# A change to a kernel

A Trainium2 kernel in Tile. Each change is traced through the code before it is run; then its result is given, and at the end why.

## The inputs

From the reference program:

~~~python
D_MODEL = 2048
BATCH = 1
SEQ = 256
DEPTH = 2
N_A_LAYERS = DEPTH // 2
N_B_LAYERS = DEPTH - N_A_LAYERS
RMS_EPS = 1e-6
ROPE_BASE = 10000.0
RET_HEADS = 8
RET_QK_DIM = D_MODEL // RET_HEADS
RET_V_DIM = 2 * D_MODEL // RET_HEADS
RET_CHUNK = 128
MLA_HEADS = D_MODEL // 128
MLA_NOPE_DIM = 128
MLA_ROPE_DIM = 64
MLA_V_DIM = 128
MLA_KV_RANK = 512
MLA_Q_RANK = 3 * MLA_KV_RANK
ATTN_BLOCK = 128
D_FF = 4 * D_MODEL
kernel_name = "yoco_retention_mla_hybrid"
_drawn_inputs = setup_inputs
def setup_inputs(seed: int = 0) -> dict:
    key = jax.random.key(seed)
    ks = jax.random.split(key, 24)
    f32 = jnp.float32
    out_gain = (2.0 * DEPTH) ** -0.5
    def w(k, shape, fan_in, gain=1.0):
        return jax.random.normal(k, shape, f32) * (gain * fan_in ** -0.5)
    def g(k, shape):
        return 1.0 + 0.02 * jax.random.normal(k, shape, f32)
    nA, nB = N_A_LAYERS, N_B_LAYERS
    ret_in_width = 2 * RET_HEADS * RET_QK_DIM + 2 * RET_HEADS * RET_V_DIM
    x = jax.random.normal(ks[0], (BATCH, SEQ, D_MODEL), f32)
    offset = jax.random.randint(ks[1], (BATCH, 1), 0, 1024, dtype=jnp.int32)
    positions = offset + jnp.arange(SEQ, dtype=jnp.int32)[None, :]
    return {
        "x": x,
        "positions": positions,
        "norm_mix": g(ks[2], (DEPTH, D_MODEL)),
        "norm_mlp": g(ks[3], (DEPTH, D_MODEL)),
        "ret_w_in": w(ks[4], (nA, D_MODEL, ret_in_width), D_MODEL),
        "ret_w_out": w(ks[5], (nA, RET_HEADS * RET_V_DIM, D_MODEL), RET_HEADS * RET_V_DIM, out_gain),
        "kv_norm_in": g(ks[6], (D_MODEL,)),
        "mla_w_kv_down": w(ks[7], (D_MODEL, MLA_KV_RANK + MLA_ROPE_DIM), D_MODEL),
        "mla_kv_norm": g(ks[8], (MLA_KV_RANK,)),
        "mla_w_kv_up": w(ks[9], (MLA_KV_RANK, MLA_HEADS * (MLA_NOPE_DIM + MLA_V_DIM)), MLA_KV_RANK),
        "mla_k_nope_norm": g(ks[10], (MLA_NOPE_DIM,)),
        "mla_k_pe_norm": g(ks[11], (MLA_ROPE_DIM,)),
        "mla_w_dq": w(ks[12], (nB, D_MODEL, MLA_Q_RANK), D_MODEL),
        "mla_q_norm": g(ks[13], (nB, MLA_Q_RANK)),
        "mla_w_uq": w(ks[14], (nB, MLA_Q_RANK, MLA_HEADS * (MLA_NOPE_DIM + MLA_ROPE_DIM)), MLA_Q_RANK),
        "mla_q_nope_norm": g(ks[15], (nB, MLA_NOPE_DIM)),
        "mla_q_pe_norm": g(ks[16], (nB, MLA_ROPE_DIM)),
        "mla_w_o": w(ks[17], (nB, MLA_HEADS * MLA_V_DIM, D_MODEL), MLA_HEADS * MLA_V_DIM, out_gain),
        "mlp_w1": w(ks[18], (DEPTH, D_MODEL, D_FF), D_MODEL),
        "mlp_w2": w(ks[19], (DEPTH, D_FF, D_MODEL), D_FF, out_gain),
    }
def setup_inputs(seed=0):
    import zlib
    import numpy as np
    out = dict(_drawn_inputs(seed))
    spreads = {}
    factors = {'norm_mix': 4.4,
     'norm_mlp': 3.551,
     'kv_norm_in': 8.0,
     'mla_kv_norm': 8.0,
     'mla_k_nope_norm': 8.0,
     'mla_k_pe_norm': 8.0,
     'mla_q_norm': 8.0,
     'mla_q_nope_norm': 8.0,
     'mla_q_pe_norm': 8.0}
    for name, (base, spread) in spreads.items():
        noise = np.random.default_rng([zlib.crc32(name.encode()), seed]).standard_normal(out[name].shape)
        drawn = base * np.exp(spread * noise) if base else spread * noise
        out[name] = jnp.asarray(drawn.astype(out[name].dtype))
    for name, factor in factors.items():
        out[name] = (out[name] * factor).astype(out[name].dtype)
    return out
~~~

## The kernel

This version passes the check below.

~~~python
import math
from contextlib import ExitStack
import numpy as np
import concourse.bass as bass
import concourse.tile as tile
from concourse import mybir
from concourse._compat import with_exitstack
F32 = mybir.dt.float32
F32R = mybir.dt.float32r
BF16 = mybir.dt.bfloat16
I32 = mybir.dt.int32
AF = mybir.ActivationFunctionType
ALU = mybir.AluOpType
AX = mybir.AxisListType
PSUM = bass.MemoryType.PSUM
P = 128
NT = 2
S = NT * P
D = 2048
KD = D // P
NB = 4
FF = 4 * D
EPS = 1e-6
RH, RDK, RDV = 8, 256, 512
MH, NOPE, ROPE, MV, KVR, QR = 16, 128, 64, 128, 512, 1536
KV_NBS, Q_NB = (320, 256), 384
GROUPS = (6, 5, 5)
PI = math.pi
G_MIX0, G_MLP0, G_KV, G_MIX1, G_MLP1 = 0, 16, 32, 48, 64
G_CKV, G_CQ, G_KN, G_QN, G_ALL = 80, 84, 96, 97, 98
C_INVR, C_INVM, C_MASK, C_ID, C_ALL = 0, 128, 160, 544, 672
MAGIC = 1.5 * 2.0**23
MAGIC_HI = 1.5 * 2.0**35
def _pi_parts():
    two_pi = 2 * PI
    c1 = round(two_pi * 2**9) / 2**9
    c2 = round((two_pi - c1) * 2**23) / 2**23
    return c1, c2, two_pi - c1 - c2
@with_exitstack
def yoco(ctx: ExitStack, tc: tile.TileContext, a):
    nc = tc.nc
    pool = ctx.enter_context(tc.tile_pool(name="sb", bufs=1))
    psum = ctx.enter_context(tc.tile_pool(name="ps", bufs=1, space=PSUM))
    def f2k(shape, name, dtype=F32):
        return pool.tile([P, *shape], dtype, tag="f2k", bufs=14, name=name)
    def small(w, name):
        return pool.tile([P, w], F32, tag="small", bufs=40, name=name)
    def shaped(t, shape):
        v = t[:, : math.prod(shape)]
        return v.rearrange("p (a b) -> p a b", a=shape[0]) if len(shape) == 2 else v
    def bank(tag, shape, name):
        t = psum.tile([P, 512], F32, tag=tag, bufs=4 if tag == "acc" else 2, name=name)
        return shaped(t, shape)
    def two_banks(name):
        return psum.tile([P, 2, 512], F32, tag="at", bufs=1, name=name)
    def act_tile(name, dtype=F32R):
        return pool.tile([P, 2, 2, S], dtype, tag="act", bufs=20, name=name)
    queue = []
    clock = [0]
    def later(n, fn):
        queue.append((clock[0] + n, len(queue), fn))
    def run_first():
        i = min(range(len(queue)), key=lambda i: queue[i][:2])
        due, _, fn = queue.pop(i)
        fn()
    def tick():
        clock[0] += 1
        while queue and min(q[0] for q in queue) <= clock[0]:
            run_first()
    def need(items, n):
        while len(items) < n:
            run_first()
    gains = pool.tile([P, G_ALL], F32, name="gains")
    cst = pool.tile([P, C_ALL], F32, name="cst")
    pos_i = pool.tile([P, NT], I32, name="pos_i")
    gpe = pool.tile([P, 2 * ROPE], F32, name="gpe")
    nc.scalar.dma_start(gains, a["gains"])
    ident = cst[:, C_ID : C_ID + P]
    mask = cst[:, C_MASK : C_MASK + 3 * P]
    neg_half = pool.tile([P, 16], F32, name="neg_half")
    nc.gpsimd.memset(neg_half, -0.5)
    warm = small(1, "warm")
    nc.scalar.copy(warm, neg_half[:, 0:1])
    x = [[pool.tile([P, 512], F32, name=f"x_{t}_{b}") for b in range(NB)] for t in range(NT)]
    def gain(col):
        return gains[:, col : col + 1]
    def rstd(total, n, w, name):
        m = small(w, f"{name}_m")
        nc.gpsimd.tensor_scalar(m, total, 1.0 / n, EPS, op0=ALU.mult, op1=ALU.add)
        r = small(w, f"{name}_r")
        nc.gpsimd.tensor_tensor(r, m, neg_half[:, :w], op=ALU.pow)
        return r
    def square_sum(src, acc, name):
        junk = pool.tile([P, 512], BF16, tag="junk", bufs=2, name=f"{name}_sq")
        nc.scalar.activation(junk[:, : src.free_size()], src, AF.Square, accum_out=acc)
    def split(h, l, src, scale=None):
        if scale is None:
            nc.scalar.copy(h, src)
            nc.vector.tensor_tensor(l, src, h.bitcast(F32), op=ALU.subtract)
        else:
            nc.scalar.activation(h, src, AF.Copy, scale=scale)
            nc.vector.scalar_tensor_tensor(
                l, src, scale, h.bitcast(F32), op0=ALU.mult, op1=ALU.subtract
            )
    def split_act(v, src, scales=(None, None)):
        if scales == (None, None):
            split(v[:, :, 0], v[:, :, 1], src)
        else:
            for j in range(2):
                split(v[:, j, 0], v[:, j, 1], src[:, j], scales[j])
    def transposed(srcs, name):
        tp = bank("tp", [2, S], name)
        for j in range(2):
            for t in range(NT):
                nc.tensor.transpose(tp[:, j, t * P : (t + 1) * P], srcs(t, j), ident)
        return tp
    def stream(w, chunk, cols, name, use, done=None, before=None):
        raw = pool.tile([P, 2048], F32, tag="raw", bufs=3, name=f"{name}_raw")
        if before is None:
            nc.sync.dma_start(raw[:, :cols], w[chunk])
        n = cols // 2
        for half in range(2):
            src = raw[:, half * n : (half + 1) * n]
            if before is not None:
                nc.sync.dma_start(src, w[chunk][:, half * n : (half + 1) * n])
                before(half)
            wh = pool.tile([P, 1024], F32R, tag="wh", bufs=5, name=f"{name}_wh{half}")
            wl = pool.tile([P, 1024], F32R, tag="wl", bufs=5, name=f"{name}_wl{half}")
            split(wh[:, :n], wl[:, :n], src)
            use(half, wh, wl)
        if done is not None:
            queue.append((clock[0] + 1, -1, done))
        tick()
    def piece(w, chunk, acc, act, g, nk, nb, name, before=None, done=None):
        if before is None:
            need(act, 2 * g + 2)
        def use(half, wh, wl):
            for j in range(2):
                k = g * 4 + half * 2 + j
                rh, rl = (v[:, j * nb : (j + 1) * nb] for v in (wh, wl))
                for t in range(NT):
                    ah, al = (act[k // 2][:, j, i, t * P : (t + 1) * P] for i in range(2))
                    nc.tensor.matmul(acc[t], ah, rh, start=k == 0, stop=False)
                    nc.tensor.matmul(acc[t], ah, rl, start=False, stop=False)
                    nc.tensor.matmul(acc[t], al, rh, start=False, stop=k == nk - 1)
        stream(
            w, chunk, 4 * nb, f"{name}{g}", use, done and (lambda: done(acc)),
            before and (lambda half: before(2 * g + half)),
        )
    def gemm_t(w, chunk0, act, nk, name, done):
        acc = accs(512, name)
        n = nk // 8
        for g in range(n):
            need(act, 4 * g + 4)
            def use(half, wh, wl):
                for j in range(4):
                    k = g * 8 + half * 4 + j
                    a = act[k // 2][:, k % 2]
                    for f in range(2):
                        cols = slice(j * 256 + f * P, j * 256 + (f + 1) * P)
                        def low():
                            nc.tensor.matmul(acc[f][:, 0:S], wl[:, cols], a[:, 0], start=False, stop=False)
                        if k > 0:
                            low()
                        nc.tensor.matmul(
                            acc[f], wh[:, cols], a.rearrange("p i s -> p (i s)"), start=k == 0, stop=k == nk - 1
                        )
                        if k == 0:
                            low()
            stream(w, chunk0 + g, 2048, f"{name}{g}", use, (lambda: done(acc)) if g == n - 1 else None)
    def accs(nb, name):
        return [bank("acc", [nb], f"{name}_acc{t}") for t in range(NT)]
    def gemm(w, chunk0, act, nk, nb, name, done, before=None):
        acc = accs(nb, name)
        n = nk // 4
        for g in range(n - 1):
            piece(w, chunk0 + g, acc, act, g, nk, nb, name, before)
        last_piece(w, chunk0, acc, act, nk, nb, name, done, before)
    def last_piece(w, chunk0, acc, act, nk, nb, name, done, before=None):
        g = nk // 4 - 1
        piece(w, chunk0 + g, acc, act, g, nk, nb, name, before, done)
    def gemm_blocks(w, chunk_of, act, nk, name, done):
        n = nk // 4
        first = [accs(512, f"{name}{b}") for b in range(2)]
        for b in range(2):
            for g in range(n - 1):
                piece(w, chunk_of(b) + g, first[b], act, g, nk, 512, f"{name}{b}")
        for b in range(2):
            last_piece(w, chunk_of(b), first[b], act, nk, 512, f"{name}{b}", lambda acc, b=b: done(b, acc))
        for b in range(2, NB):
            gemm(w, chunk_of(b), act, nk, 512, f"{name}{b}", lambda acc, b=b: done(b, acc))
    def x_block_t(b, g0s, outs, name):
        for k2 in range(2):
            tp = transposed(
                lambda t, j: x[t][b][:, (2 * k2 + j) * P : (2 * k2 + j + 1) * P], f"{name}_tp{b}{k2}"
            )
            for g0, out in zip(g0s, outs):
                v = act_tile(f"{name}{g0}_{b}{k2}")
                split_act(v, tp, [gain(g0 + b * 4 + k2 * 2 + j) for j in range(2)])
                out.append(v)
    def x_rstd(ss, name):
        r = []
        for t in range(NT):
            tot = small(1, f"{name}_tot{t}")
            nc.vector.reduce_sum(tot, ss[t], axis=AX.X)
            r.append(rstd(tot, D, 1, f"{name}{t}"))
        return r
    def add_to_x(acc, b, ss, name, scales=None):
        for t in range(NT):
            if scales is None:
                nc.vector.tensor_tensor(x[t][b], acc[t], x[t][b], op=ALU.add)
            else:
                nc.vector.scalar_tensor_tensor(x[t][b], acc[t], scales[t], x[t][b], op0=ALU.mult, op1=ALU.add)
            if ss is not None:
                square_sum(x[t][b], ss[t][:, b : b + 1], f"{name}_{t}{b}")
    def into_next(ss, g0s, outs, r, name):
        def done(b, acc, scales=None):
            add_to_x(acc, b, ss, name, scales)
            later(1, lambda: x_block_t(b, g0s, outs, name))
            if b == NB - 1:
                r.extend(x_rstd(ss, name))
        return done
    c1, c2, c3 = _pi_parts()
    pos_f = pool.tile([P, NT], F32, name="pos_f")
    def sincos(inv, w, name):
        n = NT * w
        ang = f2k([NT, w], f"{name}_ang")
        for t in range(NT):
            nc.vector.tensor_scalar(ang[:, t], inv, pos_f[:, t : t + 1], None, op0=ALU.mult)
        flat = ang.rearrange("p t w -> p (t w)")
        k = f2k([2, n], f"{name}_k")
        for i in range(2):
            nc.vector.tensor_scalar(k[:, i], flat, 1 / (2 * PI), 0.25 * i, op0=ALU.mult, op1=ALU.add)
        nc.vector.tensor_scalar(k, k, MAGIC, -MAGIC, op0=ALU.add, op1=ALU.add)
        kh = f2k([2, n], f"{name}_kh")
        nc.vector.tensor_scalar(kh, k, MAGIC_HI, -MAGIC_HI, op0=ALU.add, op1=ALU.add)
        kl = f2k([2, n], f"{name}_kl")
        nc.vector.tensor_tensor(kl, k, kh, op=ALU.subtract)
        r = f2k([2, n], f"{name}_rr")
        both = flat.unsqueeze(1).to_broadcast([P, 2, n])
        nc.vector.scalar_tensor_tensor(r, kh, -c1, both, op0=ALU.mult, op1=ALU.add)
        for kk, c in ((kl, c1), (kh, c2), (kl, c2), (k, c3)):
            nc.vector.scalar_tensor_tensor(r, kk, -c, r, op0=ALU.mult, op1=ALU.add)
        nc.vector.tensor_scalar(r[:, 1], r[:, 1], PI / 2, None, op0=ALU.add)
        nc.vector.tensor_scalar(k, r, 1 / (2 * PI), MAGIC, op0=ALU.mult, op1=ALU.add)
        nc.vector.tensor_scalar(k, k, -MAGIC, None, op0=ALU.add)
        for c in (c1, c2 + c3):
            nc.vector.scalar_tensor_tensor(r, k, -c, r, op0=ALU.mult, op1=ALU.add)
        lim = 3.1415925
        nc.vector.tensor_scalar(r, r, lim, -lim, op0=ALU.min, op1=ALU.max)
        sc = f2k([2, NT, w], f"{name}_sc")
        nc.scalar.activation(sc.rearrange("p i t w -> p i (t w)"), r, AF.Sin)
        return sc
    scale = (NOPE + ROPE) ** -0.5
    rope_tab = pool.tile([P, 2, S], F32, name="rope_tab")
    pe_tabs = [[pool.tile([P, 2, ROPE], F32, name=f"petab{t}{i}") for i in range(2)] for t in range(NT)]
    gqn = pool.tile([P, 1], F32, name="gqn")
    def mla_tables():
        sm = sincos(cst[:, C_INVM : C_INVM + 32], 32, "tm")
        for t in range(NT):
            for i, s in ((0, 1.0), (1, scale)):
                tab = pe_tabs[t][i]
                g = gpe[:, i * ROPE : (i + 1) * ROPE]
                for half in range(2):
                    cols = slice(half * 32, half * 32 + 32)
                    other = slice(32 - half * 32, 64 - half * 32)
                    nc.vector.scalar_tensor_tensor(
                        tab[:, 0, cols], sm[:, 1, t], s, g[:, cols], op0=ALU.mult, op1=ALU.mult
                    )
                    nc.vector.scalar_tensor_tensor(
                        tab[:, 1, cols], sm[:, 0, t], s * (2 * half - 1), g[:, other], op0=ALU.mult, op1=ALU.mult
                    )
    def ret_tables():
        nc.vector.tensor_copy(pos_f, pos_i)
        ret_sc.append(sincos(cst[:, C_INVR : C_INVR + 128], 128, "tr"))
    def scale_tables():
        r0.extend(x_rstd(ss0, "n0"))
        (sc,) = ret_sc
        scaled = f2k([2, NT, P], "tr_scaled")
        for t in range(NT):
            nc.vector.tensor_scalar(scaled[:, :, t], sc[:, :, t], r0[t], None, op0=ALU.mult)
        def turn():
            nc.scalar.copy(rope_tab, transposed(lambda t, j: scaled[:, j, t], "tr_tp"))
        later(1, turn)
    act0, r0, y_act, ret_sc = [], [], [], []
    def first_inputs(c):
        t = f2k([2, S], f"x0t_{c}")
        nc.sync.dma_start(t, a["xt"][:, 2 * c : 2 * c + 2, :])
        v = act_tile(f"a0_{c}")
        split_act(v, t, [gain(G_MIX0 + 2 * c + j) for j in range(2)])
        act0.append(v)
    ss0 = [small(NB, f"ss0_{t}") for t in range(NT)]
    def load_x(b):
        for t in range(NT):
            nc.sync.dma_start(x[t][b], a["x"][t * P : (t + 1) * P, b * 512 : (b + 1) * 512])
            square_sum(x[t][b], ss0[t][:, b : b + 1], f"n0_{t}{b}")
    def start(half):
        first_inputs(half)
        if half == 3:
            nc.sync.dma_start(pos_i, a["pos"])
            nc.sync.dma_start(cst, a["cst"])
            nc.sync.dma_start(gpe, a["gpe"])
        if half == 7:
            later(1, ret_tables)
            later(2, lambda: (load_x(0), load_x(1)))
            later(3, lambda: (load_x(2), load_x(3), scale_tables()))
            later(12, mla_tables)
    def ret_rope(acc, out, name, wait):
        u = f2k([2, S], f"{name}_u")
        for i in range(2):
            nc.scalar.copy(u[:, i], acc[i][:, S:])
            nc.vector.tensor_tensor(u[:, i], acc[i][:, 0:S], u[:, i], op=ALU.add)
        def rotate():
            q = f2k([2, S], f"{name}_q")
            v = f2k([2, S], f"{name}_v")
            cos = rope_tab[:, 1].unsqueeze(1).to_broadcast([P, 2, S])
            nc.vector.tensor_tensor(q, u, cos, op=ALU.mult)
            for i in range(2):
                nc.vector.tensor_tensor(v[:, i], u[:, 1 - i], rope_tab[:, 0], op=ALU.mult)
            nc.vector.tensor_tensor(q[:, 0], q[:, 0], v[:, 0], op=ALU.subtract)
            nc.vector.tensor_tensor(q[:, 1], q[:, 1], v[:, 1], op=ALU.add)
            out.append(q)
        later(wait, rotate)
    def ret_scores(h, qk, out):
        dec = f2k([S], f"dec{h}")
        nc.sync.dma_start(dec, a["decay"][h])
        def go():
            q, k = qk
            sc = bank("tp", [3 * P], f"sc{h}")
            for m in range(NT):
                dst = sc[:, m * S : m * S + S - m * P]
                for j in range(2):
                    nc.tensor.matmul(dst, k[:, j, m * P : (m + 1) * P], q[:, j, m * P : S], start=j == 0, stop=j == 1)
            st = f2k([3 * P], f"st{h}")
            nc.vector.tensor_tensor(st[:, 0:S], sc[:, 0:S], dec, op=ALU.mult)
            nc.vector.tensor_tensor(st[:, S:], sc[:, S:], dec[:, 0:P], op=ALU.mult)
            sh = f2k([3 * P], f"sh{h}", F32R)
            sl = f2k([3 * P], f"sl{h}", F32R)
            split(sh, sl, st)
            out.extend((sh, sl))
        return go
    def ret_out(h, s, v, gate):
        o = two_banks(f"o{h}")
        ys = []
        for t in range(NT):
            for m in range(t + 1):
                lo = m * S + (t - m) * P
                sh, sl = (i[:, lo : lo + P] for i in s)
                vh, vl = v[m]
                nc.tensor.matmul(o[:, t], sh, vh, start=m == 0, stop=False)
                nc.tensor.matmul(o[:, t], sh, vl, start=False, stop=False)
                nc.tensor.matmul(o[:, t], sl, vh, start=False, stop=m == t)
        for t in range(NT):
            so = small(1, f"so{h}{t}")
            square_sum(o[:, t], so, f"o{h}{t}")
            ro = rstd(so, RDV, 1, f"o{h}{t}")
            y = f2k([512], f"y{h}{t}")
            nc.vector.scalar_tensor_tensor(y, o[:, t], ro, gate[t], op0=ALU.mult, op1=ALU.mult)
            ys.append(y)
        def turn():
            for k2 in range(2):
                tp = transposed(lambda t, j: ys[t][:, (2 * k2 + j) * P : (2 * k2 + j + 1) * P], f"ytp{h}{k2}")
                yt = act_tile(f"y{h}{k2}")
                split_act(yt, tp)
                y_act.append(yt)
        later(2, turn)
    for h in range(RH):
        qk, gate, v, s = [], [], [], []
        wait = 5 if h == 0 else 0
        def gated(acc, h=h, gate=gate, wait=wait):
            src = acc
            if wait:
                src = [f2k([512], f"gate_raw{t}") for t in range(NT)]
                for t in range(NT):
                    nc.scalar.copy(src[t], acc[t])
            def silu():
                for t in range(NT):
                    g = f2k([512], f"gate{h}{t}")
                    nc.scalar.activation(g, src[t], AF.Silu, scale=r0[t])
                    gate.append(g)
            later(wait, silu)
        def valued(acc, h=h, v=v, s=s, gate=gate):
            for t in range(NT):
                vh = f2k([512], f"vh{h}{t}", F32R)
                vl = f2k([512], f"vl{h}{t}", F32R)
                split(vh, vl, acc[t], r0[t])
                v.append((vh, vl))
            later(1, lambda: ret_out(h, s, v, gate))
        def keyed(acc, h=h, qk=qk, s=s, wait=wait):
            ret_rope(acc, qk, f"rk{h}", max(wait - 4, 0))
            later(max(wait - 4, 0) + 1, ret_scores(h, qk, s))
        gemm(a["ret_w_gv"], h * 4, act0, KD, 512, f"rg{h}", gated, None if h else start)
        gemm_t(
            a["ret_w_qk"], h * 2, act0, KD, f"rq{h}",
            lambda acc, h=h, qk=qk, wait=wait: ret_rope(acc, qk, f"rq{h}", max(wait - 2, 0)),
        )
        gemm_t(a["ret_w_qk"], (RH + h) * 2, act0, KD, f"rk{h}", keyed)
        gemm(a["ret_w_gv"], (RH + h) * 4, act0, KD, 512, f"rv{h}", valued)
    ss = [small(NB, f"ss1_{t}") for t in range(NT)]
    act, r = [], []
    gemm_blocks(
        a["ret_w_out"], lambda b: b * 8, y_act, 32, "ro", into_next(ss, [G_MLP0], [act], r, "n1")
    )
    def mlp(layer, act, r, done):
        w1, w2 = a[f"mlp_w1_{layer}"], a[f"mlp_w2_{layer}"]
        f0 = 0
        r_sq = []
        for gi, nf in enumerate(GROUPS):
            hid = []
            def up(acc, f):
                u = f2k([2, S], f"u{layer}_{f}")
                for i in range(2):
                    nc.scalar.copy(u[:, i], acc[i][:, S:])
                    nc.vector.tensor_tensor(u[:, i], acc[i][:, 0:S], u[:, i], op=ALU.add)
                nc.vector.scalar_tensor_tensor(u, u, 0.0, u, op0=ALU.max, op1=ALU.mult)
                v = act_tile(f"hid{layer}_{f}")
                split_act(v, u)
                hid.append(v)
            for f in range(2 * f0, 2 * (f0 + nf)):
                gemm_t(w1, f * 2, act, KD, f"u{layer}_{f}", lambda acc, f=f: up(acc, f))
            if gi == 0:
                for t in range(NT):
                    rr = small(1, f"rr{layer}{t}")
                    nc.vector.tensor_tensor(rr, r[t], r[t], op=ALU.mult)
                    r_sq.append(rr)
            for b in range(NB):
                def add(acc, b=b, last=gi == len(GROUPS) - 1):
                    if last:
                        done(b, acc, r_sq)
                    else:
                        add_to_x(acc, b, None, "", r_sq)
                gemm(w2, b * 16 + f0, hid, 4 * nf, 512, f"d{layer}_{gi}{b}", add)
            f0 += nf
    ss = [small(NB, f"ss2_{t}") for t in range(NT)]
    act_kv, act_q, r2 = [], [], []
    mlp(0, act, r, into_next(ss, [G_KV, G_MIX1], [act_kv, act_q], r2, "n2"))
    need(r2, 2)
    def pe_rope(dst, u, src, t, i, heads):
        def tab(j, lo, n):
            return pe_tabs[t][i][:, j, lo : lo + n].unsqueeze(1).to_broadcast([P, heads, n])
        nc.vector.tensor_tensor(dst, src, tab(0, 0, 64), op=ALU.mult)
        nc.vector.tensor_tensor(u[:, :, 0:32], src[:, :, 32:64], tab(1, 0, 32), op=ALU.mult)
        nc.vector.tensor_tensor(u[:, :, 32:64], src[:, :, 0:32], tab(1, 32, 32), op=ALU.mult)
        nc.vector.tensor_tensor(dst, dst, u, op=ALU.add)
    down = [[], []]
    sck = [small(2, f"sck{t}") for t in range(NT)]
    rc, ckv = [], []
    kpe_t = pool.tile([P, S], F32, name="kpe_t")
    def downed(acc, b):
        for t in range(NT):
            d = f2k([KV_NBS[b]], f"down{t}{b}")
            nc.scalar.activation(d, acc[t], AF.Copy, scale=r2[t])
            down[t].append(d)
            square_sum(d[:, 0:S], sck[t][:, b : b + 1], f"ck{t}{b}")
        if b == 0:
            return
        kps = []
        for t in range(NT):
            tot = small(1, f"cktot{t}")
            nc.vector.reduce_sum(tot, sck[t], axis=AX.X)
            rc.append(rstd(tot, KVR, 1, f"ck{t}"))
            spe = small(1, f"spe{t}")
            raw = down[t][0][:, S:]
            square_sum(raw, spe, f"kpe{t}")
            rp = rstd(spe, ROPE, 1, f"kpe{t}")
            kp = f2k([2, 2, ROPE], f"kp{t}")
            nc.vector.tensor_scalar(kp[:, 1, 1], raw, rp, None, op0=ALU.mult)
            pe_rope(kp[:, 0, 0:1], kp[:, 1, 0:1], kp[:, 1, 1:2], t, 0, 1)
            nc.vector.tensor_copy(kp[:, 0, 1], kp[:, 0, 0])
            kps.append(kp)
        def turn():
            tp = bank("tp", [S], "kpe_tp")
            for t in range(NT):
                nc.tensor.transpose(tp[:, t * P : (t + 1) * P], kps[t][:, 0].rearrange("p h c -> p (h c)"), ident)
            nc.scalar.copy(kpe_t, tp)
            for k2 in range(2):
                tp = transposed(lambda t, j: down[t][k2][:, j * P : (j + 1) * P], f"ckvtp{k2}")
                v = act_tile(f"ckv{k2}")
                split_act(v, tp, [gain(G_CKV + 2 * k2 + j) for j in range(2)])
                ckv.append(v)
        later(2, turn)
    for b in range(2):
        gemm(a[f"mla_w_kv_down_{b}"], 0, act_kv, KD, KV_NBS[b], f"kd{b}", lambda acc, b=b: downed(acc, b))
    ssq = [small(3, f"ssq{t}") for t in range(NT)]
    cq, rq = [], []
    def queried(acc, b):
        cqb = []
        for t in range(NT):
            c = f2k([512], f"cq{b}{t}")
            nc.scalar.activation(c, acc[t], AF.Copy, scale=r2[t])
            square_sum(c, ssq[t][:, b : b + 1], f"cq{b}{t}")
            cqb.append(c)
            if b == 2:
                tot = small(1, f"cqtot{t}")
                nc.vector.reduce_sum(tot, ssq[t], axis=AX.X)
                rq.append(rstd(tot, QR, 1, f"cq{t}"))
        def turn():
            for k2 in range(2):
                tp = transposed(lambda t, j: cqb[t][:, (2 * k2 + j) * P : (2 * k2 + j + 1) * P], f"cqtp{b}{k2}")
                v = act_tile(f"cq{b}{k2}")
                split_act(v, tp, [gain(G_CQ + b * 4 + 2 * k2 + j) for j in range(2)])
                cq.append(v)
        later(1, turn)
    for b in range(3):
        gemm(a["mla_w_dq"], b * 4, act_q, KD, 512, f"dq{b}", lambda acc, b=b: queried(acc, b))
    k_t, v_s = [], []
    def keyed(acc, b):
        kv = act_tile(f"kv{b}", F32)
        kt, vt = kv[:, 0], kv[:, 1].rearrange("p t (h c) -> p t h c", h=2)
        v_s.append(vt)
        kr = []
        for t in range(NT):
            src = acc[t].rearrange("p (h c) -> p h c", h=2)
            k = f2k([2, 2, NOPE], f"kn{b}{t}")
            nc.scalar.activation(k[:, 0], src[:, :, 0:NOPE], AF.Copy, scale=rc[t])
            nc.scalar.activation(vt[:, t], src[:, :, NOPE:], AF.Copy, scale=rc[t])
            nc.vector.tensor_tensor(k[:, 1], k[:, 0], k[:, 0], op=ALU.mult)
            s2 = small(2, f"skn{b}{t}")
            nc.vector.reduce_sum(s2, k[:, 1], axis=AX.X)
            rn = rstd(s2, NOPE, 2, f"kn{b}{t}")
            nc.vector.tensor_tensor(k[:, 1], k[:, 0], rn.unsqueeze(2).to_broadcast([P, 2, NOPE]), op=ALU.mult)
            kr.append(k)
        def turn():
            tp = transposed(lambda t, j: kr[t][:, 1, j], f"kntp{b}")
            nc.scalar.activation(kt, tp, AF.Copy, scale=gain(G_KN))
            k_t.append(kt)
        later(2, turn)
    for b in range(8):
        gemm(a["mla_w_kv_up"], b, ckv, 4, 512, f"ku{b}", lambda acc, b=b: keyed(acc, b))
    nc.vector.tensor_scalar(gqn, gain(G_QN), scale, None, op0=ALU.mult)
    o_act = []
    def query(acc, b):
        qr = []
        for t in range(NT):
            q = f2k([2, 192], f"qs{b}{t}")
            nc.scalar.activation(q.rearrange("p h c -> p (h c)"), acc[t], AF.Copy, scale=rq[t])
            u = f2k([2, 192], f"qu{b}{t}")
            nc.vector.tensor_tensor(u, q, q, op=ALU.mult)
            s4 = small(4, f"sq{b}{t}")
            nc.vector.reduce_sum(s4[:, 0:2], u[:, :, 0:NOPE], axis=AX.X)
            nc.vector.reduce_sum(s4[:, 2:4], u[:, :, NOPE:], axis=AX.X)
            rn = rstd(s4[:, 0:2], NOPE, 2, f"qn{b}{t}")
            rp = rstd(s4[:, 2:4], ROPE, 2, f"qp{b}{t}")
            nc.vector.tensor_tensor(
                q[:, :, 0:NOPE], q[:, :, 0:NOPE], rn.unsqueeze(2).to_broadcast([P, 2, NOPE]), op=ALU.mult
            )
            nc.vector.tensor_tensor(
                q[:, :, NOPE:], q[:, :, NOPE:], rp.unsqueeze(2).to_broadcast([P, 2, ROPE]), op=ALU.mult
            )
            flat = u.rearrange("p h c -> p (h c)")
            pe = flat[:, 0 : 2 * ROPE]
            tmp = flat[:, 2 * ROPE : 4 * ROPE].rearrange("p (h c) -> p h c", h=2)
            pe_rope(pe.rearrange("p (h c) -> p h c", h=2), tmp, q[:, :, NOPE:], t, 1, 2)
            qr.append((q, pe))
        def turn():
            tp = transposed(lambda t, j: qr[t][0][:, j, 0:NOPE], f"qntp{b}")
            qt = f2k([2, S], f"qt{b}")
            nc.scalar.activation(qt, tp, AF.Copy, scale=gqn)
            tp = bank("tp", [S], f"qptp{b}")
            for t in range(NT):
                nc.tensor.transpose(tp[:, t * P : (t + 1) * P], qr[t][1], ident)
            qpe = f2k([S], f"qpe{b}")
            nc.scalar.copy(qpe, tp)
            later(1, lambda: score(b, qt, qpe))
        later(3, turn)
    def score(b, qt, qpe):
        sc = two_banks(f"s{b}")
        for hh in range(2):
            rows = slice(hh * ROPE, (hh + 1) * ROPE)
            for t in range(NT):
                dst = sc[:, hh, t * P : t * P + (t + 1) * P]
                qs = slice(t * P, (t + 1) * P)
                n = (t + 1) * P
                nc.tensor.matmul(dst, qt[:, hh, qs], k_t[b][:, hh, :n], start=True, stop=False)
                nc.tensor.matmul(dst, qpe[rows, qs], kpe_t[rows, :n], start=False, stop=True)
        p = [f2k([2, (t + 1) * P], f"p{b}{t}") for t in range(NT)]
        for t in range(NT):
            cols = slice(t * P, t * P + (t + 1) * P)
            cut = mask[:, cols].unsqueeze(1).to_broadcast([P, 2, (t + 1) * P])
            nc.vector.tensor_tensor(p[t], sc[:, :, cols], cut, op=ALU.add)
        neg = small(4, f"mx{b}")
        den = small(4, f"den{b}")
        inv = small(4, f"inv{b}")
        for t in range(NT):
            nc.vector.tensor_reduce(neg[:, 2 * t : 2 * t + 2], p[t], axis=AX.X, op=ALU.max, negate=True)
        for t in range(NT):
            for hh in range(2):
                i = 2 * t + hh
                view = p[t][:, hh]
                nc.scalar.activation(view, view, AF.Exp, bias=neg[:, i : i + 1], accum_out=den[:, i : i + 1])
        nc.vector.reciprocal(inv, den)
        for t in range(NT):
            for hh in range(2):
                i = 2 * t + hh
                view = p[t][:, hh]
                nc.vector.tensor_scalar(view, view, inv[:, i : i + 1], None, op0=ALU.mult)
        def turn():
            pt = []
            for hh in range(2):
                tp = bank("tp", [3 * P], f"ptp{b}{hh}")
                for i, src in enumerate((p[0][:, hh], p[1][:, hh, 0:P], p[1][:, hh, P:])):
                    nc.tensor.transpose(tp[:, i * P : (i + 1) * P], src, ident)
                o = f2k([3 * P], f"pt{b}{hh}")
                nc.scalar.copy(o, tp)
                pt.append(o)
            later(1, lambda: values(b, pt))
        later(2, turn)
    def values(b, pt):
        o = bank("tp", [2, S], f"ao{b}")
        for hh in range(2):
            nc.tensor.matmul(o[:, hh], v_s[b][:, 0, hh], pt[hh][:, 0:S], start=True, stop=False)
            nc.tensor.matmul(o[:, hh, P:S], v_s[b][:, 1, hh], pt[hh][:, S:], start=False, stop=True)
        v = act_tile(f"ot{b}")
        split_act(v, o)
        o_act.append(v)
    for b in range(8):
        gemm(a["mla_w_uq"], b * 3, cq, 12, Q_NB, f"uq{b}", lambda acc, b=b: query(acc, b))
    ss = [small(NB, f"ss3_{t}") for t in range(NT)]
    act, r = [], []
    gemm_blocks(a["mla_w_o"], lambda b: b * 4, o_act, KD, "wo", into_next(ss, [G_MLP1], [act], r, "n3"))
    def finish(b, acc, scales):
        add_to_x(acc, b, None, "", scales)
        for t in range(NT):
            nc.sync.dma_start(a["out"][t * P : (t + 1) * P, b * 512 : (b + 1) * 512], x[t][b])
    mlp(1, act, r, finish)
    while queue:
        run_first()
def _chunks(w, nb, kb=4):
    k, n = w.shape
    w = w.reshape(k // (kb * P), kb, P, n // nb, nb).transpose(3, 0, 2, 1, 4)
    return np.ascontiguousarray(w).reshape(-1, P, kb * nb)
def _constants():
    f = np.float32
    inv = []
    for dim in (RDK, ROPE):
        e = np.arange(0, dim, 2, dtype=np.float64) / dim
        inv.append(f(1.0) / (10000.0**e).astype(f))
    row = np.concatenate(inv)
    cst = np.zeros((P, C_ALL), f)
    cst[:, C_INVR : C_INVR + 160] = row
    i = np.arange(P)
    causal = np.where(i[None, :] <= i[:, None], 0.0, -1e30)
    cst[:, C_MASK : C_MASK + 3 * P] = np.concatenate([causal, np.zeros((P, P)), causal], axis=1)
    cst[:, C_ID : C_ID + P] = np.eye(P)
    lg = np.log1p(-np.exp2(-5.0 - np.arange(RH, dtype=np.float64)))
    diff = np.arange(S)[None, :] - i[:, None]
    dec = np.where(diff >= 0, np.exp(np.maximum(diff, 0) * lg[:, None, None]), 0.0) * RDK**-0.5
    return cst, dec.astype(f)
def kernel(**inputs):
    import concourse.bacc as bacc
    from concourse.bass_utils import run_bass_kernel_spmd
    g = {n: np.asarray(v) for n, v in inputs.items()}
    x = g["x"][0]
    def cols(v):
        return v.reshape(-1, P).T
    mix, mlp = g["norm_mix"], g["norm_mlp"]
    gains = np.concatenate(
        [cols(v) for v in (
            mix[0], mlp[0], g["kv_norm_in"], mix[1], mlp[1], g["mla_kv_norm"], g["mla_q_norm"][0],
            g["mla_k_nope_norm"], g["mla_q_nope_norm"][0],
        )], axis=1)
    gpe = np.concatenate([g["mla_k_pe_norm"], g["mla_q_pe_norm"][0]])
    cst, dec = _constants()
    w_in = g["ret_w_in"][0]
    arrays = {
        "x": x,
        "xt": x.T.reshape(KD, P, S).transpose(1, 0, 2),
        "pos": g["positions"].reshape(NT, P).T,
        "gains": gains,
        "gpe": np.broadcast_to(gpe, (P, 2 * ROPE)),
        "cst": cst,
        "decay": dec,
        "ret_w_qk": _chunks(w_in[:, : 2 * RH * RDK], RDK, 8),
        "ret_w_gv": _chunks(np.concatenate([w_in[:, -RH * RDV :], w_in[:, 2 * RH * RDK : -RH * RDV]], axis=1), RDV),
        "ret_w_out": _chunks(g["ret_w_out"][0], 512),
        "mla_w_kv_up": _chunks(g["mla_w_kv_up"], 512),
        "mla_w_dq": _chunks(g["mla_w_dq"][0], 512),
        "mla_w_uq": _chunks(g["mla_w_uq"][0], Q_NB),
        "mla_w_o": _chunks(g["mla_w_o"][0], 512),
    }
    down = g["mla_w_kv_down"]
    arrays["mla_w_kv_down_0"] = _chunks(np.concatenate([down[:, :256], down[:, 512:]], axis=1), KV_NBS[0])
    arrays["mla_w_kv_down_1"] = _chunks(down[:, 256:512], KV_NBS[1])
    for i in range(2):
        arrays[f"mlp_w1_{i}"] = _chunks(g["mlp_w1"][i], 256, 8)
        arrays[f"mlp_w2_{i}"] = _chunks(g["mlp_w2"][i], 512)
    arrays = {n: np.ascontiguousarray(v) for n, v in arrays.items()}
    nc = bacc.Bacc("TRN2", target_bir_lowering=False, num_devices=1)
    aps = {
        n: nc.dram_tensor(f"in_{n}", v.shape, mybir.dt.from_np(v.dtype), kind="ExternalInput").ap()
        for n, v in arrays.items()
    }
    aps["out"] = nc.dram_tensor("out_0", (S, D), F32, kind="ExternalOutput").ap()
    with tile.TileContext(nc) as tc:
        yoco(tc, aps)
    r = run_bass_kernel_spmd(nc, [{f"in_{n}": v for n, v in arrays.items()}], core_ids=[0])
    return r.results[0]["out_0"].reshape(1, S, D)
~~~

## The check

Each version is built for the chip and then run in the instruction-level simulator with its race detector on. The run must end, and the outputs must be finite and agree with the reference within bounds. A version can fail by a data race, a semaphore race, a deadlock, NaN or inf, wrong values, a read of memory that it has not written, or a refusal by the build. The simulator fills memory that was never written with NaN and refuses most reads of bytes that still belong to an earlier tile. Tile gives a tile its slot at its first write; tiles of one tag take their slots in the order in which the code first writes them, while other ready work may be reordered; a deadlock over slots is found when the kernel is built.

## Change 1, to the kernel above

~~~diff
--- before.py
+++ after.py
@@ -1,3 +1,4 @@
+import itertools
 import math
 from contextlib import ExitStack
 import numpy as np
@@ -19,10 +20,9 @@
 D = 2048
 KD = D // P
 NB = 4
-FF = 4 * D
 EPS = 1e-6
 RH, RDK, RDV = 8, 256, 512
-MH, NOPE, ROPE, MV, KVR, QR = 16, 128, 64, 128, 512, 1536
+NOPE, ROPE, MV, KVR, QR = 128, 64, 128, 512, 1536
 KV_NBS, Q_NB = (320, 256), 384
 GROUPS = (6, 5, 5)
 PI = math.pi
@@ -56,9 +56,9 @@
     def act_tile(name, dtype=F32R):
         return pool.tile([P, 2, 2, S], dtype, tag="act", bufs=20, name=name)
     queue = []
-    clock = [0]
+    clock, count = [0], itertools.count()
     def later(n, fn):
-        queue.append((clock[0] + n, len(queue), fn))
+        queue.append((clock[0] + n, next(count), fn))
     def run_first():
         i = min(range(len(queue)), key=lambda i: queue[i][:2])
         due, _, fn = queue.pop(i)
@@ -120,13 +120,21 @@
             nc.sync.dma_start(raw[:, :cols], w[chunk])
         n = cols // 2
         for half in range(2):
-            src = raw[:, half * n : (half + 1) * n]
-            if before is not None:
-                nc.sync.dma_start(src, w[chunk][:, half * n : (half + 1) * n])
-                before(half)
             wh = pool.tile([P, 1024], F32R, tag="wh", bufs=5, name=f"{name}_wh{half}")
             wl = pool.tile([P, 1024], F32R, tag="wl", bufs=5, name=f"{name}_wl{half}")
-            split(wh[:, :n], wl[:, :n], src)
+            cuts = 1
+            if before is not None:
+                cuts = 1 if half else 2
+                m = n // cuts
+                for i in range(cuts):
+                    lo = half * n + i * m
+                    nc.sync.dma_start(raw[:, lo : lo + m], w[chunk][:, lo : lo + m])
+                    if i == 0:
+                        before(half)
+            m = n // cuts
+            for i in range(cuts):
+                lo = half * n + i * m
+                split(wh[:, i * m : (i + 1) * m], wl[:, i * m : (i + 1) * m], raw[:, lo : lo + m])
             use(half, wh, wl)
         if done is not None:
             queue.append((clock[0] + 1, -1, done))
@@ -205,20 +213,30 @@
             nc.vector.reduce_sum(tot, ss[t], axis=AX.X)
             r.append(rstd(tot, D, 1, f"{name}{t}"))
         return r
-    def add_to_x(acc, b, ss, name, scales=None):
-        for t in range(NT):
-            if scales is None:
-                nc.vector.tensor_tensor(x[t][b], acc[t], x[t][b], op=ALU.add)
-            else:
-                nc.vector.scalar_tensor_tensor(x[t][b], acc[t], scales[t], x[t][b], op0=ALU.mult, op1=ALU.add)
+    def add_to_x(acc, b, ss, name):
+        for t in range(NT):
+            nc.vector.tensor_tensor(x[t][b], acc[t], x[t][b], op=ALU.add)
             if ss is not None:
                 square_sum(x[t][b], ss[t][:, b : b + 1], f"{name}_{t}{b}")
-    def into_next(ss, g0s, outs, r, name):
-        def done(b, acc, scales=None):
-            add_to_x(acc, b, ss, name, scales)
+    row = pool.tile([P, S], F32, name="row")
+    def token_row(r, row, name):
+        wide = f2k([NT, P], f"{name}_wide")
+        for t in range(NT):
+            nc.vector.tensor_copy(wide[:, t], r[t].to_broadcast([P, P]))
+        def turn():
+            tp = bank("tp", [S], f"{name}_rtp")
+            for t in range(NT):
+                nc.tensor.transpose(tp[:, t * P : (t + 1) * P], wide[:, t], ident)
+            nc.scalar.copy(row, tp)
+        later(2, turn)
+    def into_next(ss, g0s, outs, r, name, row=None):
+        def done(b, acc):
+            add_to_x(acc, b, ss, name)
             later(1, lambda: x_block_t(b, g0s, outs, name))
             if b == NB - 1:
                 r.extend(x_rstd(ss, name))
+                if row is not None:
+                    token_row(r, row, name)
         return done
     c1, c2, c3 = _pi_parts()
     pos_f = pool.tile([P, NT], F32, name="pos_f")
@@ -226,37 +244,43 @@
         n = NT * w
         ang = f2k([NT, w], f"{name}_ang")
         for t in range(NT):
-            nc.vector.tensor_scalar(ang[:, t], inv, pos_f[:, t : t + 1], None, op0=ALU.mult)
+            nc.gpsimd.tensor_scalar(ang[:, t], inv, pos_f[:, t : t + 1], None, op0=ALU.mult)
         flat = ang.rearrange("p t w -> p (t w)")
         k = f2k([2, n], f"{name}_k")
         for i in range(2):
-            nc.vector.tensor_scalar(k[:, i], flat, 1 / (2 * PI), 0.25 * i, op0=ALU.mult, op1=ALU.add)
-        nc.vector.tensor_scalar(k, k, MAGIC, -MAGIC, op0=ALU.add, op1=ALU.add)
+            nc.gpsimd.tensor_scalar(k[:, i], flat, 1 / (2 * PI), 0.25 * i, op0=ALU.mult, op1=ALU.add)
+        nc.gpsimd.tensor_scalar(k, k, MAGIC, -MAGIC, op0=ALU.add, op1=ALU.add)
         kh = f2k([2, n], f"{name}_kh")
-        nc.vector.tensor_scalar(kh, k, MAGIC_HI, -MAGIC_HI, op0=ALU.add, op1=ALU.add)
+        nc.gpsimd.tensor_scalar(kh, k, MAGIC_HI, -MAGIC_HI, op0=ALU.add, op1=ALU.add)
         kl = f2k([2, n], f"{name}_kl")
-        nc.vector.tensor_tensor(kl, k, kh, op=ALU.subtract)
+        nc.gpsimd.tensor_tensor(kl, k, kh, op=ALU.subtract)
         r = f2k([2, n], f"{name}_rr")
         both = flat.unsqueeze(1).to_broadcast([P, 2, n])
-        nc.vector.scalar_tensor_tensor(r, kh, -c1, both, op0=ALU.mult, op1=ALU.add)
+        part = f2k([2, n], f"{name}_part")
+        def less(dst, src, kk, c):
+            nc.gpsimd.tensor_scalar(part, kk, c, None, op0=ALU.mult)
+            nc.gpsimd.tensor_tensor(dst, src, part, op=ALU.subtract)
+        less(r, both, kh, c1)
         for kk, c in ((kl, c1), (kh, c2), (kl, c2), (k, c3)):
-            nc.vector.scalar_tensor_tensor(r, kk, -c, r, op0=ALU.mult, op1=ALU.add)
-        nc.vector.tensor_scalar(r[:, 1], r[:, 1], PI / 2, None, op0=ALU.add)
-        nc.vector.tensor_scalar(k, r, 1 / (2 * PI), MAGIC, op0=ALU.mult, op1=ALU.add)
-        nc.vector.tensor_scalar(k, k, -MAGIC, None, op0=ALU.add)
+            less(r, r, kk, c)
+        nc.gpsimd.tensor_scalar(r[:, 1], r[:, 1], PI / 2, None, op0=ALU.add)
+        nc.gpsimd.tensor_scalar(k, r, 1 / (2 * PI), MAGIC, op0=ALU.mult, op1=ALU.add)
+        nc.gpsimd.tensor_scalar(k, k, -MAGIC, None, op0=ALU.add)
         for c in (c1, c2 + c3):
-            nc.vector.scalar_tensor_tensor(r, k, -c, r, op0=ALU.mult, op1=ALU.add)
+            less(r, r, k, c)
         lim = 3.1415925
-        nc.vector.tensor_scalar(r, r, lim, -lim, op0=ALU.min, op1=ALU.max)
-        sc = f2k([2, NT, w], f"{name}_sc")
-        nc.scalar.activation(sc.rearrange("p i t w -> p i (t w)"), r, AF.Sin)
-        return sc
+        nc.gpsimd.tensor_scalar(r, r, lim, -lim, op0=ALU.min, op1=ALU.max)
+        def finish():
+            sc = f2k([2, NT, w], f"{name}_sc")
+            nc.scalar.activation(sc.rearrange("p i t w -> p i (t w)"), r, AF.Sin)
+            return sc
+        return finish
     scale = (NOPE + ROPE) ** -0.5
     rope_tab = pool.tile([P, 2, S], F32, name="rope_tab")
     pe_tabs = [[pool.tile([P, 2, ROPE], F32, name=f"petab{t}{i}") for i in range(2)] for t in range(NT)]
     gqn = pool.tile([P, 1], F32, name="gqn")
     def mla_tables():
-        sm = sincos(cst[:, C_INVM : C_INVM + 32], 32, "tm")
+        sm = sincos(cst[:, C_INVM : C_INVM + 32], 32, "tm")()
         for t in range(NT):
             for i, s in ((0, 1.0), (1, scale)):
                 tab = pe_tabs[t][i]
@@ -275,7 +299,7 @@
         ret_sc.append(sincos(cst[:, C_INVR : C_INVR + 128], 128, "tr"))
     def scale_tables():
         r0.extend(x_rstd(ss0, "n0"))
-        (sc,) = ret_sc
+        sc = ret_sc[0]()
         scaled = f2k([2, NT, P], "tr_scaled")
         for t in range(NT):
             nc.vector.tensor_scalar(scaled[:, :, t], sc[:, :, t], r0[t], None, op0=ALU.mult)
@@ -302,8 +326,9 @@
             nc.sync.dma_start(gpe, a["gpe"])
         if half == 7:
             later(1, ret_tables)
-            later(2, lambda: (load_x(0), load_x(1)))
-            later(3, lambda: (load_x(2), load_x(3), scale_tables()))
+            for b in range(NB):
+                later(2 + b, lambda b=b: load_x(b))
+            later(5, scale_tables)
             later(12, mla_tables)
     def ret_rope(acc, out, name, wait):
         u = f2k([2, S], f"{name}_u")
@@ -366,7 +391,7 @@
         later(2, turn)
     for h in range(RH):
         qk, gate, v, s = [], [], [], []
-        wait = 5 if h == 0 else 0
+        wait = 7 if h == 0 else 0
         def gated(acc, h=h, gate=gate, wait=wait):
             src = acc
             if wait:
@@ -399,12 +424,11 @@
     ss = [small(NB, f"ss1_{t}") for t in range(NT)]
     act, r = [], []
     gemm_blocks(
-        a["ret_w_out"], lambda b: b * 8, y_act, 32, "ro", into_next(ss, [G_MLP0], [act], r, "n1")
+        a["ret_w_out"], lambda b: b * 8, y_act, 32, "ro", into_next(ss, [G_MLP0], [act], r, "n1", row)
     )
-    def mlp(layer, act, r, done):
+    def mlp(layer, act, row, done):
         w1, w2 = a[f"mlp_w1_{layer}"], a[f"mlp_w2_{layer}"]
         f0 = 0
-        r_sq = []
         for gi, nf in enumerate(GROUPS):
             hid = []
             def up(acc, f):
@@ -412,28 +436,25 @@
                 for i in range(2):
                     nc.scalar.copy(u[:, i], acc[i][:, S:])
                     nc.vector.tensor_tensor(u[:, i], acc[i][:, 0:S], u[:, i], op=ALU.add)
-                nc.vector.scalar_tensor_tensor(u, u, 0.0, u, op0=ALU.max, op1=ALU.mult)
+                both = row.unsqueeze(1).to_broadcast([P, 2, S])
+                nc.vector.scalar_tensor_tensor(u, u, 0.0, both, op0=ALU.max, op1=ALU.mult)
+                nc.scalar.activation(u, u, AF.Square)
                 v = act_tile(f"hid{layer}_{f}")
                 split_act(v, u)
                 hid.append(v)
             for f in range(2 * f0, 2 * (f0 + nf)):
                 gemm_t(w1, f * 2, act, KD, f"u{layer}_{f}", lambda acc, f=f: up(acc, f))
-            if gi == 0:
-                for t in range(NT):
-                    rr = small(1, f"rr{layer}{t}")
-                    nc.vector.tensor_tensor(rr, r[t], r[t], op=ALU.mult)
-                    r_sq.append(rr)
             for b in range(NB):
                 def add(acc, b=b, last=gi == len(GROUPS) - 1):
                     if last:
-                        done(b, acc, r_sq)
+                        done(b, acc)
                     else:
-                        add_to_x(acc, b, None, "", r_sq)
+                        add_to_x(acc, b, None, "")
                 gemm(w2, b * 16 + f0, hid, 4 * nf, 512, f"d{layer}_{gi}{b}", add)
             f0 += nf
     ss = [small(NB, f"ss2_{t}") for t in range(NT)]
     act_kv, act_q, r2 = [], [], []
-    mlp(0, act, r, into_next(ss, [G_KV, G_MIX1], [act_kv, act_q], r2, "n2"))
+    mlp(0, act, row, into_next(ss, [G_KV, G_MIX1], [act_kv, act_q], r2, "n2"))
     need(r2, 2)
     def pe_rope(dst, u, src, t, i, heads):
         def tab(j, lo, n):
@@ -617,12 +638,12 @@
         gemm(a["mla_w_uq"], b * 3, cq, 12, Q_NB, f"uq{b}", lambda acc, b=b: query(acc, b))
     ss = [small(NB, f"ss3_{t}") for t in range(NT)]
     act, r = [], []
-    gemm_blocks(a["mla_w_o"], lambda b: b * 4, o_act, KD, "wo", into_next(ss, [G_MLP1], [act], r, "n3"))
-    def finish(b, acc, scales):
-        add_to_x(acc, b, None, "", scales)
+    gemm_blocks(a["mla_w_o"], lambda b: b * 4, o_act, KD, "wo", into_next(ss, [G_MLP1], [act], r, "n3", row))
+    def finish(b, acc):
+        add_to_x(acc, b, None, "")
         for t in range(NT):
             nc.sync.dma_start(a["out"][t * P : (t + 1) * P, b * 512 : (b + 1) * 512], x[t][b])
-    mlp(1, act, r, finish)
+    mlp(1, act, row, finish)
     while queue:
         run_first()
 def _chunks(w, nb, kb=4):
~~~

### Trace

1. The hunks, in order.
- `itertools` is imported; `FF` and `MH` go.
- `later` numbers entries with `next(count)` instead of `len(queue)`.
- `stream` allocates `wh`/`wl` before the DMA. With `before` set, half 0 is loaded and split in two cuts.
- `add_to_x` loses `scales`.
- New tile `row` [P, 256] and `token_row`: an f2k tile `wide`, a "tp" bank, and a queued `turn` that writes `row`. `into_next` takes an optional `row`.
- `sincos` moves to GpSimd, adds f2k tile `part`, and returns `finish`, which allocates `sc`.
- `load_x` is spread over four ticks, `scale_tables` is at 5, and `wait` becomes 7.
- `mlp` takes `row` for `r`. `up` multiplies by `row`, then squares. `r_sq` goes.

2. Names first. Are `FF` or `MH` still used? The printed code has no other use of either. `mlp` calls `done(b, acc)`, and both `into_next`'s `done(b, acc)` and `finish(b, acc)` accept that. In the constants, `row = np.concatenate(inv)` is local to another function. These close.

3. Stream cuts. For rg0, cols = 2048 and n = 1024. Half 0 has cuts 2 and m = 512: lo = 0 and 512, both loaded, with `before(0)` after the first. Then `wh[:, 0:512]` and `wh[:, 512:1024]` are split from `raw[:, 0:512]` and `raw[:, 512:1024]`. Half 1 has cuts 1, lo = 1024 and m = 1024. When `before is None`, cuts = 1, lo = half*n and m = n, as before. Every byte that `use` reads is written. wh and wl have 5 slots; their earlier tiles were already used by matmuls issued before. `before` allocates no wh. Closed by `lo = half * n + i * m`.

4. Schedule of head 0. `start(7)` runs in g = 3 of rg0 at clock 3. Dues: `ret_tables` 4, `load_x(0..3)` 5, 6, 7, 8, `scale_tables` 8, `mla_tables` 15. The tie at 8 goes by count, so `load_x(3)` comes before `scale_tables`, and `x_rstd(ss0)` sees all four columns. `ret_sc[0]` was filled at 4. `scale_tables` queues `turn` (writing rope_tab) at 9.

`gated` fires at 4 and sets `silu` for 11. rq0's done is at 6, wait 5, rotate at 11. rk0's done is at 8, wait 3, rotate at 11, scores at 12. rope_tab (9) precedes rotate (11), and r0 (8) precedes silu (11). rv0 ends at 12, after r0. `ret_out` is due at 13, when gate, v and s are full. All ordered.

5. f2k slots, 14 of them; could the new holding of `rr` until `finish` deadlock? First writes in order: x0t 1-8, gate_raw 9-10, ang, k, kh, kl, rr, part 11-16, u_q 17, u_k 18, dec 19, sc 20, scaled 21, gates 22-23, q/v 24-27, vh/vl 28-31, st/sh/sl 32-34.

At number 20 the live tiles are at most gate_raw (2), rr, u_q, u_k, dec: far below 14. Even under strict rotation, 23 needs 9 (gate_raw0, last read by 22), 31 needs 17 (u_q, last read by rotate) and 33 needs 19 (dec, last read by st). No tile waits for one whose last reader comes later in the code. `token_row`'s `wide` adds one live tile while few others are held.

6. GpSimd operands. `ang`, `k`, `kh`, `r` and `part` are all SBUF tiles, so the no-PSUM rule is not touched. Does back-to-back GpSimd work need waits? Tile adds the semaphores between instructions that touch the same tile bytes. Arithmetically, `less` computes src − kk·c in two roundings. The c1 products were exact by the split into kh/kl, and c2 and c3 are small, so the error stays near fp32 level. In the last pass k is 0 or ±1, so k·c1 is exact. Closed.

7. Algebra of `row`. Before: acc scaled by r², with relu(u)². Now: (relu(u)·r)², with r per token. Hidden units are on partitions and tokens on the free axis, so `row[p, s] = r[s]` is wanted. `wide[:, t]` is r[t] broadcast along free; its transpose gives out[i, s] = wide[s, i] = r[s] for each partition i. The value is right.

8. Who writes `row` before its first read? The only writer is `nc.scalar.copy(row, tp)` inside `token_row`'s `turn`, queued by `later(2, turn)`. The first reader is `both = row.unsqueeze(1)...` in `up`, used at once by `scalar_tensor_tensor(u, u, 0.0, both, ...)`.

Let the last chunk of ret_w_out block b = 3 tick the clock to c. Its done runs in that tick: `later(1, x_block_t)` is due c+1 and `token_row`'s `turn` is due c+2.

9. Now mlp(0), f = 0. `gemm_t` has nk = 16, so n = 2 chunks. For g = 0, `need(act, 4)`: blocks 0 to 2 have already given 6 entries, so nothing is popped. Its stream ticks to c+1, and `x_block_t(3)` brings act to 8. For g = 1, `need(act, 8)` pops nothing. Its stream appends `(clock[0] + 1, -1, done)`, which is (c+2, -1). The tick sets the clock to c+2.

The queue holds (c+2, -1, done) and (c+2, count ≥ 0, turn). `run_first` takes the minimum of `queue[i][:2]`, and −1 sorts first. So `up(acc, 0)` is traced before `turn`.

10. Could anything run `turn` earlier? `need` is the only other caller of `run_first` at that point, and it pops nothing. `later`'s new count never goes below 0. No other line writes `row` before this. So the multiply for f = 0 in layer 0 reads `row` with no prior write in program order. Tile tracks dependencies by access history, so the later write would be ordered after this read, not before it.

11. Layer 1 has the same order. wo's b = 3 done at c', up for f = 0 at (c'+2, -1), turn after. There `row` holds layer 0's r, so f = 0 would use a stale factor: wrong values, met later than the layer 0 read.

12. Weighing. Slots, the head 0 schedule and the cuts hold. The certain fault, fixed by code order alone, is the read of `row` before its first write in layer 0. Memory never written would be NaN in the simulator and the read itself is a failure. A complaint from the build about a tile with no slot, or a report as NaN, are lesser possibilities. Forecast: a read of unwritten memory.

Verdict before the run: it reads memory that it has not written, or goes out of bounds (chance of passing: 4 in 100).

### Result

The version read memory that it had not written, or went out of bounds.

~~~text
RuntimeError: Attempt to read data for sbuf tensor row_78 (id: 20) accessed memory that's uninitialized
~~~

## Trying a fix

Steps 8 to 10 found this: `row_78` in the message is the tile `row`, read by `up` for f = 0. The repair must trace `token_row`'s `turn` by clock c+1. A delay of 1 supplies that, and also mends layer 1's stale read of step 11.

~~~diff
--- before.py
+++ after.py
@@ -229,5 +229,5 @@
                 nc.tensor.transpose(tp[:, t * P : (t + 1) * P], wide[:, t], ident)
             nc.scalar.copy(row, tp)
-        later(2, turn)
+        later(1, turn)
     def into_next(ss, g0s, outs, r, name, row=None):
         def done(b, acc):
~~~

`turn` now falls due at c+1, behind `x_block_t(3)` by count, while `up` for f = 0 falls due at c+2. Both layers therefore write `row` before its first reader. The "tp" bank order shifts, but the transposes need only `wide`, already written in the `done` that queued `turn`. No tile is added. The remaining risk is a fault after the first MLP that the early stop hid, such as a value out of bounds; the algebra of step 7 makes it small. Chance of passing: 92 in 100.

The patched version passed the check.

The run confirms that `row` is written before its first read and that the outputs are within bounds; the version was not run on a chip. The patch cures the fault. It traces the transposes of `wide` ahead of f = 0's second chunk of matmuls, where change 1 had them behind it. "by clock c+1" is too strict: an entry (c+2, -1) appended before `up`'s would also go first. "The "tp" bank order shifts" is false: `x_block_t(3)`'s banks still come before `token_row`'s.

## Why change 1 failed

The deciding rule is in the code: `run_first` takes the least `queue[i][:2]`, so at one due clock a completion appended with −1 overtakes any `later` entry. Tile orders accesses as traced, so it keeps a read that is traced ahead of its write. Before the change, the factor `r_sq` was computed in `mlp`'s own code from `r`, which `done` had already filled, so no queued callback stood between.

A chip would compute with wrong factors (not run): in layer 0, f = 0 would be scaled by bytes that are not `r`, and in layer 1 by layer 0's factors.

The trace in hindsight. The forecast was right, and steps 8 to 10 decided it. Step 5 has one wrong order, without effect on its count: `less` writes `part` before `r`, so `part` is first written as number 15 and `rr` as number 16. The result settles that the failure is reported as an unwritten read, which step 12 had left beside a build complaint or NaN. Step 11's second fault was never reached in the failing run; the patched version lacks it, since the same `later(1, turn)` serves both layers. Step 5's remark that `wide` meets few held tiles was not counted out, but the patched version passed the build's slot check.

To carry over. When a change has a deferred callback fill a tile, see that the callback is traced before the tile's first reader: compare the due times, the tie-break and any `need` that may run it early. Here a completion queued with −1 overtakes every `later` entry still queued for the same due clock.
